# A change to a kernel

A Trainium2 kernel in raw Bass. Each change is traced through the code before it is run; then its result is given, and at the end why.

## The inputs

From the reference program:

~~~python
D_MODEL = 2048
BATCH = 1
SEQ = 256
DEPTH = 2
MIX_WIDTH = D_MODEL
EPS = 1e-6
BLOCK = 128
NEG = -1e30
SWA_WIDTH = MIX_WIDTH // 2
SWA_HEAD_DIM = 64
SWA_Q_HEADS = SWA_WIDTH // SWA_HEAD_DIM
SWA_KV_HEADS = 2
SWA_GROUP = SWA_Q_HEADS // SWA_KV_HEADS
WINDOW = 128
MLA_WIDTH = MIX_WIDTH - SWA_WIDTH
MLA_V_DIM = 128
MLA_HEADS = MLA_WIDTH // MLA_V_DIM
MLA_NOPE_DIM = 128
MLA_ROPE_DIM = 64
MLA_QK_DIM = MLA_NOPE_DIM + MLA_ROPE_DIM
Q_LORA_RANK = 384
KV_LORA_RANK = 256
ROPE_THETA = 10000.0
A_Q = SWA_Q_HEADS * SWA_HEAD_DIM
A_KV = SWA_KV_HEADS * SWA_HEAD_DIM
A_GATE = SWA_WIDTH
B_GATE = MLA_WIDTH
IN_WIDTH = A_Q + 2 * A_KV + A_GATE + Q_LORA_RANK + KV_LORA_RANK + MLA_ROPE_DIM + B_GATE
GRID_W = 64
CTX_LEN = 256
GLA_HEADS = 4
GLA_DK = 256
GLA_DV = 256
GLA_KEY_W = GLA_HEADS * GLA_DK
GLA_VAL_W = GLA_HEADS * GLA_DV
GLA_GATE_RANK = 16
GLA_TAU = 16.0
GLA_CHUNK = 64
CONV_W = D_MODEL // 2
CONV_K = 3
POOL_W = D_MODEL
POOL_WINDOWS = (2, 4, 8, 16)
LN_EPS = 1e-5
def setup_inputs(seed=0):
    out = dict(first_inputs(seed))
    for name, value in second_inputs(seed + 1).items():
        if name != "x":
            out[name + "_2"] = value
    return out
def setup_inputs(seed=0):
    import zlib
    import numpy as np
    out = dict(_drawn_inputs(seed))
    spreads = {}
    factors = {'attn_norm_g': 6.713,
     'swa_sinks': 3.79,
     'q_a_norm_g': 8.0,
     'kv_a_norm_g': 8.0,
     'final_norm_g': 2.761,
     'ctx_2': 6.278,
     'c_ctx_2': 8.0,
     'b_ada_2': 6.702,
     'w_gate_f_2': 8.0,
     'b_gate_f_2': 41.666,
     'w_gate_b_2': 8.0,
     'b_gate_b_2': 35.73,
     'gla_norm_w_2': 64.0,
     'pool_scale_2': 46.945}
    for name, (base, spread) in spreads.items():
        noise = np.random.default_rng([zlib.crc32(name.encode()), seed]).standard_normal(out[name].shape)
        drawn = base * np.exp(spread * noise) if base else spread * noise
        out[name] = jnp.asarray(drawn.astype(out[name].dtype))
    for name, factor in factors.items():
        out[name] = (out[name] * factor).astype(out[name].dtype)
    return out
~~~

## The kernel

This version passes the check below. Parts that the changes do not touch are left out, as marked.

~~~python
import concourse.bass as bass
from concourse import mybir
from contextlib import ExitStack
F32 = mybir.dt.float32
F32R = mybir.dt.float32r
ALU = mybir.AluOpType
ACT = mybir.ActivationFunctionType
AX = mybir.AxisListType
P = 128
TOK = 256
TT = TOK // P
D = 2048
KT = D // P
COLS = 512
KPB = 2
BLK = KPB * COLS
# ... lines 17 to 20 left out
DEPTH = 2
# ... lines 22 to 38 left out
GA, MIDQ, GB, MIDKV, OUTA, OUTB = 32, 48, 52, 68, 72, 88
G_GA, G_MIDQ, G_GB, G_MIDKV, G_OUTA, G_OUTB, G_LAYER = 4, 6, 9, 11, 15, 19, 23
G_BLOCK1 = DEPTH * G_LAYER
AH, AD = 16, 64
MH, MD, MR = 8, 128, 64
MLA_SCALE = float(MD + MR) ** -0.5
# ... lines 45 to 48 left out
def layer_turns(l):
    t = [("x", l, m) for m in (range(4, 8) if l else range(8))]
    t += [("k", l, 0), ("qa", l, 0)] + [("m", l, 0, w, j) for w in range(2) for j in range(2)]
    t += [("qa", l, c) for c in range(1, 4)] + [("lat", l, i) for i in range(3)]
# ... lines 53 to 60 left out
TURNS = [t for l in range(DEPTH) for t in layer_turns(l)] + [("x", DEPTH, m) for m in range(4, 8)]
TURN = {name: n + 1 for n, name in enumerate(TURNS)}
HIGHS = [t for t in TURNS if t[0] in ("x", "lat", "ya", "yb")]
HIGH = {name: n + 1 for n, name in enumerate(HIGHS)}
# ... lines 65 to 74 left out
def at(start, size):
    return slice(start, start + size) if isinstance(start, int) else bass.ds(start, size)
class Chain:
    def __init__(self, eng, sem):
        self.eng, self.sem, self.n, self.before = eng, sem, 0, 0
# ... lines 80 to 83 left out
def build(nc, A, out):
    ctx = ExitStack()
    with ctx:
# ... lines 87 to 104 left out
        stage = sb("stage", [P, RING, BLK])
        wh = sb("wh", [P, SPLITS, KPB, COLS], F32R)
        wl = sb("wl", [P, SPLITS, KPB, COLS], F32R)
        tailr = sb("tailr", [P, 2, COLS], F32R)
# ... lines 109 to 115 stand in the diff
        lxl = sb("lxl", [P, 5, TOK], F32R)
        pa = sb("pa", [P, 2304])
        tab = sb("tab", [P, 1152])
        ident = sb("ident", [P, P])
        ones = sb("ones", [P, P])
        ones_r = sb("ones_r", [P, P], F32R)
        L = [ps(f"L{b}", [P, TT, COLS]) for b in range(2)]
        TP = [ps(f"TP{b}", [P, 2, TOK]) for b in range(2)]
        AB = [ps(f"AB{b}", [P, COLS]) for b in range(2)]
        def ar(a, *shape):
            n = 1
            for s in shape:
                n *= s
            v = arena[:, a:a + n]
            if len(shape) == 2:
                v = v.rearrange("p (a b) -> p a b", a=shape[0])
            elif len(shape) == 3:
                v = v.rearrange("p (a b c) -> p a b c", a=shape[0], b=shape[1])
            return v
# ... lines 135 to 147 stand in the diff
        Kf, Vf = (Xf[:, 2048 * k:2048 * k + 2048].rearrange("p (t n) -> p t n", t=TT) for k in range(2))
        masks, shifts = tab[:, 0:896], tab[:, 896:1152]
        Tb = [pa[:, 512 * b:512 * b + 512].rearrange("p (a b) -> p a b", a=2) for b in range(2)]
        pr = [pa[:, 384 * b:384 * b + 384] for b in range(2)]
        pt = [pa[:, 768 + 384 * b:768 + 384 * b + 384] for b in range(2)]
        rt = [ar(8192 + 512 * b, 512).rearrange("p (t h r) -> p t h r", t=TT, h=8) for b in range(4)]
        def head_tile(first, rest, base, m):
            return first[:, m, :] if m < 4 else rest[:, (m - 4) // 2, base + TOK * (m % 2):base + TOK * (m % 2) + TOK]
# ... lines 156 to 159 left out
        def values_of(h):
            return AB[(h + 1) % 2][:, 384:512] if h < AH else AB[h % 2][:, 0:2 * MD]
# ... lines 162 to 173 left out
        tp_ready, xh_ready = sem("tp_ready"), sem("xh_ready")
# ... lines 175 to 188 left out
        def once(name):
            if name not in made:
                made[name] = sem(name)
            return made[name]
# ... lines 193 to 201 left out
        gate_split = [tailr[0:GK, 0, :], tailr[0:GK, 1, :], flat[0][0:GK, 768:1280], flat[0][0:GK, 0:512]]
# ... lines 203 to 212 left out
        def gate_sums(layer, half):
            high = flat[0][:, 0:1024] if half else tailr[:].rearrange("p a b -> p (a b)")
            return high, flat[1][:, 0:1024], macc[:, 1 - layer * half, :]
        ZT, gateT = ar(0, KT, TOK), ar(4096, KT, TOK)
        first_gate = ar(10240, TT, COLS)
# ... lines 218 to 226 left out
        def edge_pair(v, first, stride, b):
            v, a = pair_from(v, first, stride)
            return v[:, :, a:a + 513 - 2 * b:2 * b].rearrange("p w (n o) -> p w n o", o=1)\
                .to_broadcast([P, 2, TOK // b, b])
        block = ctx.enter_context(nc.Block())
        def split_hi(act, R, s):
            act.wait_ge(full[s], 16 * R + 16)
            act.wait_ge(split_free, 8 * R + s + 1)
            nc.scalar.activation(wh[:, s % SPLITS].rearrange("p a b -> p (a b)"), stage[:, s % RING, :],
                                 ACT.Copy).then_inc(hi_ready, 1)
# ... lines 237 to 245 left out
        def split_lo(dve, R, s):
            dve.wait_ge(hi_ready, 8 * R + s + 1)
            nc.vector.tensor_tensor(wl[:, s % SPLITS].rearrange("p a b -> p (a b)"), stage[:, s % RING, :],
                                    wh[:, s % SPLITS].rearrange("p a b -> p (a b)").bitcast(F32),
                                    ALU.subtract).then_inc(lo_ready, 1)
# ... lines 251 to 281 left out
        def products(dst, slot, k, kt, start, x=(xth, xtl), tiles=range(TT), width=COLS):
# ... lines 283 to 290 left out
        def high_products(dst, slot, kt, start, x=(xth, xtl), tiles=range(TT), width=COLS):
# ... lines 292 to 297 left out
        def low_products(dst, slot, kt, x=(xth, xtl), tiles=range(TT), width=COLS):
# ... lines 299 to 380 left out
        class Uses:
# ... lines 382 to 386 left out
            def hi(self):
                self.h += 1
                return self.h
        def bank_free(m):
            return tp_free[(m - 1) % 2]
        def turned(eng, m):
            eng.wait_ge(bank_free(m), (m + 1) // 2)
        def turn_in(pe, m, srcs, width=P):
            bank = TP[(m - 1) % 2]
# ... lines 396 to 400 left out
            last.then_inc(tp_ready, 1)
        def transposes(pe, u, srcs, width=P):
            turn_in(pe, u.take()[1], srcs, width)
        def turn_hi(act, link, m, dst, scale=None, bias=None):
            bank, n = TP[(m - 1) % 2], dst.shape[1]
            act.wait_ge(tp_ready, m)
            src = bank
            if bias is not None:
                T = Tb[(m - 1) % 2]
# ... lines 410 to 418 left out
            nc.scalar.activation(dst, src[:, 0:n, :], ACT.Copy).then_inc(xh_ready, 1)
        def turn_lo(dve, m, h, hi, lo, scaled, scale=None):
            src, n = (Tb if scaled else TP)[(m - 1) % 2], hi.shape[1]
            dve.wait_ge(xh_ready, h)
            if scale is not None:
# ... lines 424 to 426 left out
                ins.then_inc(bank_free(m), 1)
                return
            nc.vector.tensor_tensor(lo, src[:, 0:n, :], hi.bitcast(F32), ALU.subtract).then_inc(bank_free(m), 1)
# ... lines 430 to 450 left out
        def xt_act(act, u, link, groups, scale=None, bias=None):
# ... lines 452 to 467 left out
        def stats_dve(dve, e, ranges, src, dst, eps):
# ... lines 469 to 473 left out
            nc.vector.reciprocal(dst, dst).then_inc(st_rs, 1)
# ... lines 475 to 482 left out
        def weight_of(p):
# ... lines 484 to 491 left out
            half, g, m = (p - OUTA) // 16, (p - OUTA) % 16 // 4, p % 4
            return OUTA + 8 * g + 4 * half + m
        @block.sync
        def _(sp):
            x = A["x"][0].rearrange("(t p) n -> p t n", p=P)
            for l in range(DEPTH):
                for p in range(N_LAYER):
# ... lines 499 to 503 left out
                    if p == 16:
                        sp.wait_ge(st_sum, 2 * l + 1)
                        sp.dma_start(tail, A["w_tail"][l, :, :]).then_inc(tail_full, 16)
# ... lines 507 to 525 left out
        def mod_op(dve, l, i, o, both, half=0):
# ... lines 527 to 545 left out
        def mod_columns_from(src, which, layer, c, scale):
            nc.vector.scalar_tensor_tensor(out=mcols[:, which, at(c, 8)], in0=src, scalar=1.0 if scale else 0.0,
                                           in1=bcols[:, layer].rearrange("p a b -> p (a b)")[:, at(c, 8)],
                                           op0=ALU.add, op1=ALU.add).then_inc(mod_cols, 1)
        def mod_columns(dve, n, w, turns, which, layer, c, scale):
            if MOD_COLS[n] + w:
                dve.wait_ge(mod_cols, MOD_COLS[n] + w)
            for j, m in enumerate(turns):
                dve.wait_ge(tp_ready, m)
                nc.vector.tensor_reduce(msum[:, 4 * j:4 * j + 4], TP[(m - 1) % 2].rearrange("p a (c n) -> p (a c) n", n=P),
                                        AX.X, ALU.add).then_inc(bank_free(m), 1)
            for m in turns:
                turned(dve, m)
            mod_columns_from(msum, which, layer, c, scale)
        def mod_columns_odd(dve):
            dve.wait_ge(mod_summed, 1)
            mod_columns_from(AB[1][:, 384 + 8:392 + 8], 2, 1, 8, False)
        @block.gpsimd
        def _(pool):
# ... lines 565 to 567 left out
            def head_ready(hd):
# ... lines 569 to 576 left out
                c = slice(GD * hd, GD * hd + GD)
# ... lines 578 to 586 left out
            for cp, both in MOD_SEQ:
                for n in range(KT):
# ... lines 589 to 592 left out
                    if unit == MOD_UNITS:
                        for dst, src in others:
                            pool.dma_start(dst, src).then_inc(tables_loaded, 16)
# ... lines 596 to 598 left out
                    pool.dma_start(mstage[:, unit % MOD_UNITS, :].rearrange("p (c n) -> p c n", c=2),
                                   WM[n // KPB, :, 2 * cp:2 * cp + 2, COLS * k:COLS * k + COLS])\
# ... lines 601 to 603 left out
        def _(act):
# ... lines 605 to 611 left out
            hi = Slots(act, split_hi)
# ... lines 613 to 615 left out
            def turn_modulated(m, which):
                if m < SLOTS:
                    xt_act(act, u, link, ALL_KT[m:m + 1], scale=lambda kt: mcols[:, which, KT + kt:KT + kt + 1],
                           bias=lambda kt: mcols[:, which, kt:kt + 1])
            def turn(name, dst, scale=None, bias=None):
                turn_hi(act, link, TURN[name], dst, scale, bias)
# ... lines 622 to 629 left out
            def attention_layer(l):
                N0, G0, H0, e0 = N_LAYER * l, G_LAYER * l, HEADS * l, 2 * l
                def evac(g, bank, done, dst, scale, fn=ACT.Copy, width=COLS):
# ... lines 633 to 636 left out
                    for t in range(TT):
                        ins = nc.scalar.activation(dst(t), L[bank][:, t, 0:width], fn, scale=scale(t))
                    ins.then_inc(psum_free, 1)
                def evac_in(g, done, fn=ACT.Copy, bank=None):
                    width = NARROW if g == 1 else COLS
                    evac(g, (G0 + (g if bank is None else bank)) % 2, done, lambda t: PROJ[:, t, 512 * g:512 * g + width],
# ... lines 643 to 645 left out
                        act.wait_ge(st_rs, e0 + 2)
                    evac(g, (G0 + g) % 2, done, lambda t: PROJ[:, t, 512 + 512 * g:1024 + 512 * g], lambda t: rstd2[:, t:t + 1])
                def evac_kv(j):
                    if j == 0:
# ... lines 650 to 655 stand in the diff
                    act.wait_ge(ng_ready, H0 + h + 1)
                    for t in range(TT):
                        a, w = (0, 128) if t == 0 else (128, 256)
                        ins = nc.scalar.activation(pr[b][:, a:a + w], pr[b][:, a:a + w], ACT.Exp,
                                                   bias=ngm[:, 2 * b + t:2 * b + t + 1],
                                                   scale=1.0 if swa else MLA_SCALE,
# ... lines 662 to 666 left out
                def probs_turned(h):
                    m = TURN["t", l, h]
                    act.wait_ge(tp_ready, m)
                    nc.scalar.activation(pt[h % 2], TP[(m - 1) % 2].rearrange("p a b -> p (a b)")[:, 0:384],
                                         ACT.Copy).then_inc(bank_free(m), 1)
                if l == 0:
                    act.wait_ge(once("gcols_loaded"), 16)
                    for m in range(4):
                        turn_x(l, m)
                        hi()
                    act.wait_ge(c_loaded, 16)
                    nc.scalar.activation(scols[:], ccols[:], ACT.Silu).then_inc(silu_c, 1)
                for n in range(4, 36):
# ... lines 680 to 690 left out
                    hi()
                    if n == 11:
                        act.wait_ge(st_rs, e0 + 1)
                        act.wait_ge(tables_loaded, 16 * 4)
                    if n % 8 == 3 and n > 8:
                        evac_in((n - 11) // 8, n - 3)
# ... lines 697 to 703 stand in the diff
                    turn(("lat", l, i), kts(lxh, a, n), [gcols[:, l, KT + a + j:KT + a + j + 1] for j in range(n)])
                stats_act_root(act, rstd2, e0 + 1)
                probs(0)
                for h in range(AH):
                    if h == AH - 1:
                        turn(("ya", l, 0), kts(xth, 0))
                    if h == 2:
                        act.wait_ge(tail_full, 16 * l + 16)
                        nc.scalar.activation(tailh, tail, ACT.Copy).then_inc(once("tail_hi"), 1)
                    hi()
# ... lines 714 to 717 left out
                    if h == 14:
                        evac_in(7, MIDKV, bank=G_GB + 1)
# ... lines 720 to 724 left out
                    hi()
# ... lines 726 to 733 left out
                    if h == 10:
                        evac_in(6, GB + 8, ACT.Silu, bank=G_GB)
# ... lines 736 to 740 left out
                hi()
                evac_kv(3)
                hi()
                turn(("ya", l, 3), kts(xth, 6))
                hi()
                act.wait_ge(psum_free, G0 + G_GB + 2 + 2)
                nc.scalar.activation(PROJ[:, :, 3584:4096], PROJ[:, :, 3584:4096], ACT.Silu).then_inc(once("last_gate"), 1)
                hi()
                probs(AH)
                for m in range(MH):
                    h = AH + m
                    hi(2 if m < 4 else 1)
# ... lines 753 to 757 left out
                for n in range(18):
                    hi()
# ... lines 760 to 773 left out
            def evac_to(base, pair, tile):
                def evac(i, b):
                    for t in range(TT):
                        ins = nc.scalar.activation(arena[:, at(base + pair * i + tile * t + 512 * b, 512)], L[b][:, t, :], ACT.Copy)
                    ins.then_inc(psum_free, 1)
                return evac
            def low_rank_part(n):
                act.wait_ge(once("r_ready"), n)
                nc.scalar.activation(rank, AB[1][32:64, 0:TOK], ACT.Copy).then_inc(once("r_part"), 1)
            def low_rank_high(n):
                act.wait_ge(once("r_sum"), n)
                for a in (0, 64):
                    ins = nc.scalar.activation(rt_split[a:a + 32, :], rank, ACT.Copy)
                ins.then_inc(once("r_high"), 1)
            def gate_row_high(layer, half):
                act.wait_ge(mod_sum, mod_done(0, (11 if layer else 8) + half))
                if layer and not half:
                    act.wait_ge(once("gt_ready"), 4)
                high, _, acc = gate_sums(layer, half)
                nc.scalar.activation(high, acc, ACT.Copy).then_inc(once("gate_row_hi"), 1)
            nc.scalar.activation(ones_r[:], ones[:], ACT.Copy).then_inc(once("ones_rounded"), 1)
            evac_ctx = evac_to(0, 2048, 1024)
            def keep_x(c):
                cs = slice(COLS * c, COLS * c + COLS)
                act.dma_start(A["x_kept"][:, :, cs], X[:, :, cs]).then_inc(once("x_kept"), 16)
            for n in range(4, 36):
# ... lines 800 to 805 left out
                hi()
                if n == 12:
                    act.wait_ge(once("wr_loaded"), 16)
                    nc.scalar.activation(wr[:, :, 0:32], pa[:, 1024:1536].rearrange("p (a b) -> p a b", a=KT), ACT.Copy)\
# ... lines 810 to 818 left out
                if 24 <= n < 28:
                    c = n - 24
                    act.wait_ge(once("gate_w"), 64)
                    nc.scalar.activation(gate_split[c], gate_full[:, 512 * c:512 * c + 512], ACT.Copy)\
# ... lines 823 to 860 left out
            for m in range(16):
                n = 4 * (m // 8) + m % 4
                if m % 8 < 4:
# ... lines 864 to 868 left out
                    nc.scalar.activation(E, AB[n % 2][:, :], ACT.Exp, scale=1.0 / 16).then_inc(once("e_ready"), 1)
                else:
                    act.wait_ge(once("state_ready"), n + 1)
                    nc.scalar.activation(ar(4096 + 512 * n, 512), AB[n % 2][:, :], ACT.Copy).then_inc(once("state_done"), 1)
# ... lines 873 to 883 left out
            def decay_abs(hd):
                act.wait_ge(mod_cols, MOD_COLS[7])
                z_uses.clear()
                for d in range(2):
                    bank, m = u.take()
                    z_uses.append(m)
                    act.wait_ge(tp_ready, m)
# ... lines 891 to 921 left out
            for hd in range(GH):
# ... lines 923 to 936 left out
                for v, b in enumerate(LEVELS + [128]):
# ... lines 938 to 953 left out
                    if (hd, v) == (2, 6):
                        for m in z_uses:
                            act.wait_ge(tp_ready, m)
# ... lines 957 to 1002 left out
            def row_load(layer, name, offset):
                src = A["b_ada"][layer, 2 * D:3 * D] if name == "b_ada" else A[name][layer, :]
                act.dma_start(ar(offset, D), src.partition_broadcast(P))\
                    .then_inc(once(f"{name}_row"), 16)
            row_load(0, "b_ada", 4096)
            for c, dst in enumerate((ar(14336, 1024), pa[:, 1024:2048])):
                act.dma_start(dst, A["ln_b"][0, 1024 * c:1024 * c + 1024].partition_broadcast(P))\
                    .then_inc(once("ln_b_row0"), 16)
            evac_ga(1)
            def scaled(t):
                act.wait_ge(once("ln_nmr"), t + 1)
                for c in (2, 3):
                    x = X[:, t, COLS * c:COLS * c + COLS]
                    nc.scalar.activation(x, x, ACT.Identity, scale=rstd[:, t:t + 1], bias=nmr[:, t:t + 1])\
                        .then_inc(once("ln_second"), 1)
            def turn_quad(q, t):
                m = u.take()[1]
                bank, T = quad(m)
                act.wait_ge(tp_ready, m)
                for j in range(4):
                    kt = 4 * q + j
                    ins = nc.scalar.activation(T[:, P * j:P * j + P], bank[:, P * j:P * j + P], ACT.Identity,
                                               scale=mcols[:, 2, KT + kt:KT + kt + 1], bias=mcols[:, 2, kt:kt + 1])
                link(ins)
                nc.scalar.activation(quad_of(xth, q, t), T.rearrange("p (a b) -> p a b", a=4), ACT.Copy).then_inc(xh_ready, 1)
            for n in range(4, 33):
                if n == 32:
                    stats_act_root(act, rstd[:, 0:1], 2 * DEPTH + 2)
                hi()
# ... lines 1032 to 1040 left out
            hi()
            act.wait_ge(once("odd_cols"), 2)
            turn_quad(0, 0)
            hi()
            turn_quad(1, 0)
            stats_act_root(act, rstd[:, 1:2], 2 * DEPTH + 3)
            hi()
# ... lines 1048 to 1054 left out
            def evac_odd(r):
                slots_done(act, ODD + 8 * r + 8)
                bank = L[r % 2]
                for b in range(2):
                    if r == 0:
                        ins = nc.scalar.activation(first_gate[:, b, :], bank[:, b, :], ACT.Copy)
                    else:
                        kt = 4 * (ODD_ORDER[r] % 4) + 2 * b
                        ins = nc.scalar.activation((ZT if r < 5 else gateT)[:, kt:kt + 2, :], quarters(bank)[:, 2 * b:2 * b + 2, :],
                                                   ACT.Copy if r < 5 else ACT.Silu)
                ins.then_inc(psum_free, 1)
            def first_gate_turned():
                for i in range(2):
                    bank, m = u.take()
                    act.wait_ge(tp_ready, m)
                    nc.scalar.activation(gateT[:, 2 * i:2 * i + 2, :], bank[:, :, :], ACT.Silu).then_inc(bank_free(m), 1)
            def pooled_high(m):
                slots_done(act, ODD + 57 + m)
                act.wait_ge(once("pooled"), m // 2 + 1)
                nc.scalar.activation(kts(xth, 2 * m), ZT[:, 2 * m:2 * m + 2, :], ACT.Copy).then_inc(once("z_high"), 1)
            for n in range(4, 68):
                hi()
# ... lines 1077 to 1086 left out
            hi(4)
            for i in range(4):
                if i:
                    hi(2)
# ... lines 1091 to 1093 left out
                nc.scalar.activation(kts(xth, 4 * i, 4), ZT[:, 4 * i:4 * i + 4, :], ACT.Copy).then_inc(once("y_high"), 1)
# ... lines 1095 to 1097 left out
            hi(OUTO + 4 * SLOTS - hi.n)
# ... lines 1099 to 1101 left out
        def _(dve):
# ... lines 1103 to 1111 left out
            def turn(name, hi, low, scaled, scale=None):
                turn_lo(dve, TURN[name], HIGH[name], hi, low, scaled, scale)
            def turn_x(l, m):
                scale = [gcols[:, l, 2 * m + j:2 * m + j + 1] for j in range(2)] if l < DEPTH else None
                turn(("x", l, m), kts(xth, 2 * m), kts(xtl, 2 * m), l == DEPTH, scale)
            def turn_lat(l, i):
# ... lines 1118 to 1134 stand in the diff
            def attention_layer(l):
                N0, G0, H0, e0 = N_LAYER * l, G_LAYER * l, HEADS * l, 2 * l
                cos, sin = rope_t[:, 0], rope_t[:, 1]
                mods = iter([(1, o, True) for o in range(2 * KT)])
                def mod(k=1):
                    for _ in range(k):
                        mod_op(dve, l, *next(mods))
                def mod_unit(i, w):
                    mod_columns(dve, 2 * l + i, w, [TURN["m", l, i, w, j] for j in range(2)], 1 - w, 0, 8 * l + KT * i, i == 1)
                def rope_k():
# ... lines 1145 to 1151 stand in the diff
                    nc.vector.tensor_tensor(t1, x1, cos, ALU.mult)
                    nc.vector.tensor_tensor(t2, x2, sin, ALU.mult)
                    nc.vector.tensor_tensor(t3, x2, cos, ALU.mult)
                    link(nc.vector.tensor_tensor(t4, x1, sin, ALU.mult))
                    for j in range(2):
                        nc.vector.tensor_tensor(krr[:, :, j, 0:32], t1, t2, ALU.subtract)
# ... lines 1158 to 1160 left out
                def rope_q(step):
# ... lines 1162 to 1169 left out
                    elif step < 4:
                        nc.vector.tensor_tensor(rt[2][:, t], x2, cb, ALU.mult)
                        link(nc.vector.tensor_tensor(rt[3][:, t], x1, sbb, ALU.mult))
                    else:
                        nc.vector.tensor_tensor(x1, rt[0][:, t], rt[1][:, t], ALU.subtract)
# ... lines 1175 to 1177 left out
                def scores(h):
# ... lines 1179 to 1181 left out
                    link(nc.vector.scalar_tensor_tensor(out=pr[b], in0=D3 if swa else M3,
                                                        scalar=-SLOPES[h] if swa else 1.0,
                                                        in1=AB[b][:, 0:384], op0=ALU.mult, op1=ALU.add))
                    nc.vector.tensor_reduce(mx[:, 2 * b:2 * b + 1], pr[b][:, 0:128], AX.X, ALU.max)
                    link(nc.vector.tensor_reduce(mx[:, 2 * b + 1:2 * b + 2], pr[b][:, 128:384], AX.X, ALU.max))
                    if swa:
                        nc.vector.tensor_scalar(ngm[:, 2 * b:2 * b + 2], mx[:, 2 * b:2 * b + 2],
                                                sinks[:, l, h:h + 1], -1.0, ALU.max, ALU.mult).then_inc(ng_ready, 1)
# ... lines 1190 to 1195 stand in the diff
                    a, w = (2048 + AD * h, AD) if swa else (3072 + MD * (h - AH), MD)
                    if h in (0, 8):
                        dve.wait_ge(psum_free, G0 + G_GA + h // 8 + 1 + 2)
                    if h == AH:
# ... lines 1200 to 1214 left out
                def evac_add(half, g):
                    slots_done(dve, N0 + (OUTB if half else OUTA) + 4 * g + 4)
                    b = (G0 + (G_OUTB if half else G_OUTA) + g) % 2
                    for t in range(TT):
                        xs = X[:, t, COLS * g:COLS * g + COLS]
# ... lines 1220 to 1226 left out
                for n in range(4, 36):
# ... lines 1228 to 1231 left out
                    lo()
                    mod_op(dve, l, 0, n - 4, True)
                    if n == 28:
# ... lines 1235 to 1242 stand in the diff
                nc.vector.tensor_scalar(rstd2[:, 0:2], ss2[:, 0:2], 1.0 / 384, EPS, ALU.mult, ALU.add)
                nc.vector.tensor_scalar(rstd2[:, 2:4], ss2[:, 2:4], 1.0 / 256, EPS, ALU.mult, ALU.add).then_inc(st_ms, 1)
# ... lines 1245 to 1255 stand in the diff
                turn_lat(l, 1)
                turn_lat(l, 2)
                scores(0)
# ... lines 1259 to 1261 left out
                for h in range(AH):
# ... lines 1263 to 1272 left out
                    if h == 2:
                        dve.wait_ge(once("tail_hi"), l + 1)
                        nc.vector.tensor_tensor(taill, tail, tailh.bitcast(F32), ALU.subtract)\
# ... lines 1276 to 1281 left out
                copy_turned(("qr", l, 0), qrT[:, 0:2, :])
                copy_turned(("qr", l, 1), qrT[:, 2:4, :])
                lo()
                turn(("ya", l, 3), kts(xth, 6), kts(xtl, 6), False)
                copy_turned(("qn", l, 0), qkn_pair(qnT, PROJ, 512, 0))
                lo()
                copy_turned(("kn", l, 0), qkn_pair(knT, KV, 0, 0))
# ... lines 1289 to 1291 left out
                copy_turned(("qn", l, 1), qkn_pair(qnT, PROJ, 512, 1))
                copy_turned(("kn", l, 1), qkn_pair(knT, KV, 0, 1))
                lo()
                for m in range(MH):
# ... lines 1296 to 1301 left out
                    if m < 2:
                        copy_turned(("qn", l, 2 + m), qkn_pair(qnT, PROJ, 512, 2 + m))
                        copy_turned(("kn", l, 2 + m), qkn_pair(knT, KV, 0, 2 + m))
# ... lines 1305 to 1327 left out
            def mod_next(k):
                i = len(MOD_BLOCK1) + k // KT
                mod_op(dve, 0, i, k % KT, False, half=i % 2 if i < 8 else (i + 1) % 2)
# ... lines 1331 to 1336 left out
            def low_rank_sum(n):
                dve.wait_ge(once("r_part"), n)
                nc.vector.tensor_tensor(rank, AB[1][0:32, 0:TOK], rank, ALU.add).then_inc(once("r_sum"), 1)
            def gates_to_rows(n):
                dve.wait_ge(once("r_high"), n)
                nc.vector.tensor_tensor(rt_split[32:64, :], rank, rt_split[0:32, :].bitcast(F32), ALU.subtract)\
# ... lines 1343 to 1347 left out
            for n in range(4, 36):
# ... lines 1349 to 1360 left out
                if n == 12:
                    dve.wait_ge(once("wr_hi"), 1)
                    nc.vector.tensor_tensor(wr[:, :, 32:64], pa[:, 1024:1536].rearrange("p (a b) -> p a b", a=KT),
                                            wr[:, :, 0:32].bitcast(F32), ALU.subtract).then_inc(once("wr_ready"), 1)
# ... lines 1365 to 1387 left out
            for k in range(4):
# ... lines 1389 to 1392 left out
                nc.vector.tensor_tensor(LA, LA, LN, ALU.subtract).then_inc(once("la_ready"), 2)
# ... lines 1394 to 1417 left out
            def decay_logs(hd):
                dve.wait_ge(once("ln_ready"), 8 + 2 * hd + 2)
                for d in range(2):
                    bank, m = u.take()
                    dst = decays(hd)[:, 512 - 512 * d:1024 - 512 * d]
                    nc.vector.scalar_tensor_tensor(out=dst, in0=bank.rearrange("p a b -> p (a b)"), scalar=0.0, in1=dst,
                                                   op0=ALU.min, op1=ALU.subtract).then_inc(bank_free(m), 1)
            def gate_row_low(layer, half):
                high, low, acc = gate_sums(layer, half)
                dve.wait_ge(once("gate_row_hi"), 2 * layer + half + 1)
# ... lines 1428 to 1431 left out
                nc.vector.tensor_tensor(low, acc, high.bitcast(F32), ALU.subtract).then_inc(once("gate_row_lo"), 1)
# ... lines 1433 to 1448 left out
            for hd in range(GH):
# ... lines 1450 to 1453 left out
                for dst, sc in ((QT, GD ** -0.5), (KTt, 1.0)):
                    bank, m = u.take()
                    dve.wait_ge(tp_ready, m)
                    nc.vector.tensor_scalar(dst, bank.rearrange("p a b -> p (a b)"), sc, None, ALU.mult).then_inc(bank_free(m), 1)
# ... lines 1458 to 1466 left out
                def masked(v):
                    k = 9 * hd + v
                    bank = AB[(v + 1) % 2][:, 0:256].rearrange("p (j i) -> p j i", j=TT)
                    dve.wait_ge(once("lv_ready"), 8 * hd + v + 1)
                    dve.wait_ge(added, k + 1)
                    if v < len(LEVELS):
                        mk = masks[:, P * v:P * v + P].bitcast(mybir.dt.uint32).rearrange("p (a n) -> p a n", a=1)
                        nc.vector.copy_predicated(ATd, mk.to_broadcast([P, TT, P]), bank).then_inc(added, 1)
                    else:
                        nc.vector.tensor_copy(ATo, bank).then_inc(added, 1)
# ... lines 1477 to 1546 left out
            def tap(c, k):
# ... lines 1548 to 1553 left out
                dst = a_x[:, :, cs] if k == 0 else Vf[:, :, cs] if k == 2 else centre
                w = cw[k][:, cs].rearrange("p (t n) -> p t n", t=1).to_broadcast([P, TT, 512])
                nc.vector.tensor_tensor(dst, a_c[:, :, cs], w, ALU.mult).then_inc(once("tapped"), 1)
            def conv_sum(n):
# ... lines 1558 to 1560 left out
                nc.vector.tensor_tensor(centre[:, t, :], AB[n % 2][:, :], centre[:, t, :], ALU.add).then_inc(once("shift_read"), 1)
# ... lines 1562 to 1594 left out
            def gate_rows(layer, half):
# ... lines 1596 to 1600 left out
                dve.wait_ge(once("gt_done"), 4 * layer + 2 * half + 2)
# ... lines 1602 to 1631 left out
            def odd_columns():
                dve.wait_ge(once("ln_cols"), 32)
                dve.wait_ge(mod_cols, MOD_COLS[8])
                scale, shift = mcols[:, 2, KT:2 * KT], mcols[:, 2, 0:KT]
                link(nc.vector.tensor_tensor(lcols[:, 1, :], lcols[:, 1, :], scale, ALU.mult))
                nc.vector.tensor_tensor(shift, shift, lcols[:, 1, :], ALU.add).then_inc(once("odd_cols"), 1)
                nc.vector.tensor_tensor(scale, scale, lcols[:, 0, :], ALU.mult).then_inc(once("odd_cols"), 1)
# ... lines 1639 to 1651 left out
            def last_norm(t):
# ... lines 1653 to 1656 left out
                for c in range(2):
                    nc.vector.scalar_tensor_tensor(out=x[c], in0=x[c], scalar=moments[:, t, 0:1], in1=ar(12288 + 1024 * c, 1024),
                                                   op0=ALU.subtract, op1=ALU.mult).then_inc(once("x_last"), 1)
# ... lines 1660 to 1671 left out
            def turn_quad(q, t):
                T = quad(u.take()[1])[1]
                dve.wait_ge(xh_ready, u.hi())
                nc.vector.tensor_tensor(quad_of(xtl, q, t), T.rearrange("p (a b) -> p a b", a=4),
                                        quad_of(xth, q, t).bitcast(F32), ALU.subtract).then_inc(bank_free(u.n), 1)
# ... lines 1677 to 1714 left out
            def pool_rows(g, step):
# ... lines 1716 to 1718 left out
                if g == 0:
# ... lines 1720 to 1723 left out
                    else:
                        nc.vector.tensor_tensor(tokens[:, :, 0:64], tokens[:, :, 0:64], tokens[:, :, 0:64], ALU.subtract)
                        nc.vector.scalar_tensor_tensor(out=tokens[:, :, 64:256], in0=near, scalar=0.5, in1=tokens[:, :, 64:256],
                                                       op0=ALU.mult, op1=ALU.subtract).then_inc(once("pooled"), 1)
# ... lines 1728 to 1795 left out
            for g in range(4):
# ... lines 1797 to 1800 left out
                elif g:
# ... lines 1802 to 1815 left out
        def _(pe):
            u = Uses()
            pe.wait_ge(k_ready, 1)
            def warm(n):
                for _ in range(n):
                    nc.tensor.matmul(AB[0][:, 0:P], ones[:], ones[:], start=True, stop=True)
# ... lines 1822 to 1825 left out
            def turn_sums(l, i, w, turns):
                pe.wait_ge(mod_sum, mod_done(l, i + 1))
                for j, m in enumerate(turns):
                    turned(pe, m - 2)
                    for c in range(4):
                        a = 512 * j + P * c
                        last = nc.tensor.transpose(TP[(m - 1) % 2][:, c // 2, P * (c % 2):P * (c % 2) + P], macc[:, w, a:a + P], ident[:])
                    last.then_inc(tp_ready, 1)
            def odd_columns():
                pe.wait_ge(mod_sum, mod_done(0, 10))
                for j in range(8):
                    last = nc.tensor.matmul(AB[1][:, 392 + j:393 + j], macc[:, 0, P * j:P * j + P], ones[:, 0:1], start=True, stop=True)
# ... lines 1838 to 1840 left out
            def turn(name, srcs):
                turn_in(pe, TURN[name], srcs)
            def turn_rows(name, src, kt, n=2):
                turn(name, [lambda t, a=P * (kt + j): src[:, t, a:a + P] for j in range(n)])
            def turn_x(l, m):
                if l == 0:
                    pe.wait_ge(x_loaded[m // 2] if m else once("x_first"), 16)
                elif l == DEPTH:
# ... lines 1849 to 1852 left out
            def attention_layer(l):
                N0, G0, H0 = N_LAYER * l, G_LAYER * l, HEADS * l
                lx = lxh, lxl
                def step(p):
                    n = N0 + p
                    if p < GB and p >= MIDQ:
# ... lines 1859 to 1861 left out
                        elif i == 2:
# ... lines 1863 to 1868 left out
                        else:
# ... lines 1870 to 1874 left out
                            for t in range(TT):
                                xh, xl = (v[:, 2, t * P:t * P + P] for v in lx)
                                for a, b in ((xh, tailh), (xh, taill), (xl, tailh)):
# ... lines 1878 to 1880 left out
                    elif MIDKV <= p < OUTA:
                        slot(pe, n, G0 + G_MIDKV + p - MIDKV, 3, True, lx)
                    elif p >= OUTA:
                        half, g, m = (p - OUTA) // 16, (p - OUTA) % 16 // 4, p % 4
                        if g == 0:
                            turned(pe, TURN["yb" if half else "ya", l, m])
                        slot(pe, n, G0 + (G_OUTB if half else G_OUTA) + g, 8 * half + 2 * m, m == 0)
                    else:
                        q = p if p < MIDQ else p - GB
                        slot(pe, n, G0 + (0 if p < MIDQ else G_GB) + q // SLOTS, KPB * (q % SLOTS), q % SLOTS == 0,
                             width=NARROW if p // SLOTS == 1 else COLS)
                def first_slot():
# ... lines 1893 to 1899 left out
                    turned(pe, TURN["x", 0, 0])
# ... lines 1901 to 1908 left out
                def scores(h):
# ... lines 1910 to 1912 left out
                    if h >= AH:
                        pe.wait_ge(o_done, H0 + max(AH, h - 1))
                        for name in ("qn", "kn"):
                            turned(pe, TURN[name, l, (h - AH) // 2])
# ... lines 1917 to 1923 stand in the diff
                            last = nc.tensor.matmul(AB[b][:, o], qrT[:, m % 4, qs], krT[:, m // 4, keys], start=False, stop=True)
                    last.then_inc(s_ready, 1)
                def turn_probs(h):
                    m = TURN["t", l, h]
                    turned(pe, m - 2)
                    pe.wait_ge(p_ready, H0 + h + 1)
                    flat = TP[(m - 1) % 2].rearrange("p a b -> p (a b)")
                    for j in range(3):
                        last = nc.tensor.transpose(flat[:, j * P:j * P + P], pr[h % 2][:, j * P:j * P + P], ident[:])
                    last.then_inc(tp_ready, 1)
                def values(h):
                    b = h % 2
                    turned(pe, TURN["t", l, h])
                    if h < AH:
                        a, w, V = 384 + AD * (h // 8), AD, PROJ
# ... lines 1939 to 1949 left out
                for m in range(SLOTS):
# ... lines 1951 to 1954 left out
                    else:
                        turned(pe, TURN["x", l, m])
# ... lines 1957 to 1965 left out
                def turn_qa(c):
                    turn_rows(("qa", l, c), PROJ, 8 + 2 * c)
# ... lines 1968 to 1972 left out
                def turn_unit(i, w):
                    turn_sums(l, i, w, [TURN["m", l, i, w, j] for j in range(2)])
# ... lines 1975 to 1985 left out
                turned(pe, TURN["qa", l, 2])
                turned(pe, TURN["qa", l, 3])
# ... lines 1988 to 2020 left out
                turned(pe, TURN["qr", l, 0])
                turned(pe, TURN["qr", l, 1])
# ... lines 2023 to 2051 left out
            def modulation_gate(layer, half):
                high, low, _ = gate_sums(layer, half)
                pe.wait_ge(once("gate_row_lo"), 2 * layer + half + 1)
                for c in range(2):
# ... lines 2056 to 2059 left out
                    nc.tensor.matmul(AB[c][:, :], ones_r[:], low[:, cs], start=False, stop=True).then_inc(once("gt_ready"), 1)
# ... lines 2061 to 2135 left out
            def head_gates(hd):
                for d in range(2):
                    bank, m = u.take()
# ... lines 2139 to 2144 left out
                    last.then_inc(tp_ready, 1)
# ... lines 2146 to 2166 left out
            for hd in range(GH):
# ... lines 2168 to 2177 left out
                for v in range(8):
                    bank = AB[(v + 1) % 2]
# ... lines 2180 to 2183 left out
                    qs, ks = QKv[v % 2]
# ... lines 2185 to 2237 left out
            def turn_quad(q, t):
# ... lines 2239 to 2244 left out
                last.then_inc(tp_ready, 1)
# ... lines 2246 to 2342 left out
def kernel(**inputs):
# ... lines 2344 to 2348 left out
    for l in range(DEPTH):
        w = a["w_in"][l]
        qa, ka, va, ga, cq, ckv, kr, gb = np.split(w, [1024, 1152, 1280, 2304, 2688, 2944, 3008], axis=1)
        pad = np.zeros((D, 64), w.dtype)
        qa = qa.reshape(D, 2, 8, AD).transpose(0, 2, 1, 3).reshape(D, AH * AD)
# ... lines 2354 to 2399 left out
~~~

## The check

Each version is built for the chip and then run in the instruction-level simulator with its race detector on. The run must end, and the outputs must be finite and agree with the reference within bounds. A version can fail by a data race, a semaphore race, a deadlock, NaN or inf, wrong values, a read of memory that it has not written, or a refusal by the build. The simulator fills memory that was never written with NaN and refuses most reads of bytes that still belong to an earlier tile. The race detector takes semaphore waits and drains, with what follows from them, as order. Queue order serves between TensorE's matmuls and transposes, except in the row-tile case below; on another engine it does not order a compute instruction's write after an earlier compute instruction's read, whatever the distance. It also counts as data races, when nothing orders them, two engines on one PSUM bank and 32-partition quadrant, reads included; two matmuls from different row tiles of one tiling mode into one bank and quadrant; and two Pool instructions in which different Q7 cores both read or both write the same 16 partitions, the cores being counted from each operand's start partition. A wait on an engine's compute instruction covers its earlier compute instructions. Most reads of SBUF or PSUM bytes last written under another tensor's name are refused, padding included.

## Change 1, to the kernel above

~~~diff
--- before.py
+++ after.py
@@ -109,7 +109,9 @@
         xth = sb("xth", [P, KT, TOK], F32R)
         xtl = sb("xtl", [P, KT, TOK], F32R)
         X = sb("X", [P, TT, D])
+        heads_at = nc.sbuf_base + 4 * 10240
         arena = sb("arena", [P, 15360])
+        heads = nc.alloc_sbuf_tensor_at("heads", [P, 20, TOK], F32R, offset=heads_at)
         mstage = sb("mstage", [P, MOD_UNITS, 2 * COLS])
         macc = sb("macc", [P, 2, 2 * COLS])
         lxh = sb("lxh", [P, 5, TOK], F32R)
@@ -135,13 +137,15 @@
         PROJ = ar(0, TT, 4096)
         KV = ar(8192, TT, 2048)
         TB = 12288
-        qaT, kaT = ar(TB, 8, TOK), ar(TB + 2048, 2, TOK)
+        queries = [heads[:, 8 * g:8 * g + 8, :] for g in range(2)]
+        keys_hi, keys_lo = heads[:, 16:18, :], heads[:, 18:20, :]
+        HALF = [slice(0, 64), slice(64, 128)]
         qnT, knT = ar(TB, 4, TOK), ar(TB + 1024, 4, TOK)
         qrT = ar(TB + 2048, 4, TOK)
         krT = pa[:, 1792:2304].rearrange("p (a b) -> p a b", a=2)
         krr = pa[:, 1536:1792].rearrange("p (t j r) -> p t j r", t=TT, j=2)
         JUNK = 8192
-        tail, tailh, taill = ar(8192 + 2048, COLS), tailr[:, 0, :], tailr[:, 1, :]
+        tail, tailh, taill = ar(8192 + 1536, COLS), tailr[:, 0, :], tailr[:, 1, :]
         D3, M3 = tab[:, 0:384], tab[:, 384:768]
         rope_t = tab[:, 768:896].rearrange("p (k t r) -> p k t r", k=2, t=TT)
         Xf = X.rearrange("p t n -> p (t n)")
@@ -650,6 +654,13 @@
                         act.wait_ge(qr_ready, l + 1)
                     evac(j, (G0 + G_MIDKV + j) % 2, MIDKV + j + 1, lambda t: KV[:, t, 512 * j:512 * j + 512],
                          lambda t: rstd2[:, 2 + t:3 + t])
+                def queries_high(c):
+                    m = TURN["qa", l, c]
+                    act.wait_ge(tp_ready, m)
+                    for g in range(2):
+                        ins = nc.scalar.activation(queries[g][HALF[g], 2 * c:2 * c + 2, :], TP[(m - 1) % 2][HALF[g], :, :], ACT.Copy,
+                                                   scale=AD ** -0.5)
+                    ins.then_inc(once("queries_high"), 1)
                 def probs(h):
                     b = h % 2
                     swa = h < AH
@@ -697,7 +708,17 @@
                 act.wait_ge(psum_free, G0 + R_QKV + 2)
                 stats_act_sum(act, [(PROJ[:, t, 512:896], ss2[:, t:t + 1], 384) for t in range(TT)]
                               + [(PROJ[:, t, 0:256], ss2[:, 2 + t:3 + t], 256) for t in range(TT)], e0 + 1, JUNK)
-                hi(5)
+                hi(2)
+                m = TURN["k", l, 0]
+                act.wait_ge(tp_ready, m)
+                for g in range(2):
+                    for rows in HALF:
+                        ins = nc.scalar.activation(keys_hi[rows, g, :], TP[(m - 1) % 2][HALF[g], 0, :], ACT.Copy)
+                ins.then_inc(once("keys_high"), 1)
+                queries_high(0)
+                hi(3)
+                for c in range(1, 4):
+                    queries_high(c)
                 for i, (a, n) in enumerate(LAT_KT):
                     if i == 1:
                         hi()
@@ -1118,17 +1139,16 @@
                 a, n = LAT_KT[i]
                 turn(("lat", l, i), kts(lxh, a, n), kts(lxl, a, n), False,
                      [gcols[:, l, KT + a + j:KT + a + j + 1] for j in range(n)])
-            def copy_turned(name, dst, scale=None):
+            def copy_turned(name, dst):
                 m = TURN[name]
                 bank = TP[(m - 1) % 2]
                 dve.wait_ge(tp_ready, m)
                 if name[0] == "k":
-                    for j, keys in enumerate(dst):
-                        for half in range(2):
-                            p = slice(64 * half, 64 * half + 64)
-                            ins = nc.vector.tensor_copy(keys[p, half, :], bank[p, j, :])
-                elif scale:
-                    ins = nc.vector.tensor_scalar(dst, bank[:, :, :], scale, None, ALU.mult)
+                    dve.wait_ge(once("keys_high"), name[1] + 1)
+                    for half, p in enumerate(HALF):
+                        nc.vector.tensor_copy(krT[p, half, :], bank[p, 1, :])
+                    for half, p in enumerate(HALF):
+                        ins = nc.vector.tensor_tensor(keys_lo[p, half, :], bank[p, 0, :], keys_hi[p, half, :].bitcast(F32), ALU.subtract)
                 else:
                     ins = nc.vector.tensor_copy(dst, bank[:, :, :])
                 ins.then_inc(bank_free(m), 1)
@@ -1145,7 +1165,7 @@
                     dve.wait_ge(psum_free, G0 + 2 + 2)
                     x1, x2 = PROJ[:, :, 896:928], PROJ[:, :, 928:960]
                     t1, t2, t3, t4 = (ar(TB + 64 * k, TT, 32) for k in range(4))
-                    for keys in (kaT, krT):
+                    for keys in (keys_lo.bitcast(F32), krT):
                         for half in range(2):
                             ins = nc.vector.memset(keys[64 - 64 * half:128 - 64 * half, half, :], 0.0)
                     ins.then_inc(once("keys_zeroed"), 1)
@@ -1190,6 +1210,14 @@
                     else:
                         nc.vector.tensor_scalar(ngm[:, 2 * b:2 * b + 2], mx[:, 2 * b:2 * b + 2], -MLA_SCALE,
                                                 None, ALU.mult).then_inc(ng_ready, 1)
+                def queries_low(c):
+                    m = TURN["qa", l, c]
+                    dve.wait_ge(once("queries_high"), 4 * l + c + 1)
+                    for g in range(2):
+                        q = queries[g][:, 2 * c:2 * c + 2, :]
+                        ins = nc.vector.scalar_tensor_tensor(out=q[HALF[1 - g]], in0=TP[(m - 1) % 2][HALF[g], :, :], scalar=AD ** -0.5,
+                                                             in1=q[HALF[g]].bitcast(F32), op0=ALU.mult, op1=ALU.subtract)
+                    ins.then_inc(bank_free(m), 1)
                 def outputs(h):
                     b = h % 2
                     swa = h < AH
@@ -1235,8 +1263,8 @@
                         rope_k()
                 lo()
                 dve.wait_ge(once("keys_zeroed"), l + 1)
-                copy_turned(("k", l, 0), (kaT, krT))
-                copy_turned(("qa", l, 0), qaT[:, 0:2, :], AD ** -0.5)
+                copy_turned(("k", l, 0), krT)
+                queries_low(0)
                 lo()
                 mod_unit(0, 0)
                 dve.wait_ge(st_sum, e0 + 2)
@@ -1245,11 +1273,11 @@
                 lo()
                 mod_unit(0, 1)
                 lo()
-                copy_turned(("qa", l, 1), qaT[:, 2:4, :], AD ** -0.5)
-                copy_turned(("qa", l, 2), qaT[:, 4:6, :], AD ** -0.5)
+                queries_low(1)
+                queries_low(2)
                 mod()
                 lo()
-                copy_turned(("qa", l, 3), qaT[:, 6:8, :], AD ** -0.5)
+                queries_low(3)
                 turn_lat(l, 0)
                 mod()
                 lo()
@@ -1917,7 +1945,9 @@
                     for q, keys, o in ((0, slice(0, P), slice(0, P)), (1, slice(0, TOK), slice(P, 384))):
                         qs = slice(q * P, q * P + P)
                         if h < AH:
-                            last = nc.tensor.matmul(AB[b][:, o], qaT[:, h % 8, qs], kaT[:, h // 8, keys], start=True, stop=True)
+                            q = queries[h // 8][:, h % 8, qs]
+                            nc.tensor.matmul(AB[b][:, o], q, keys_hi[:, h // 8, keys], start=True, stop=False)
+                            last = nc.tensor.matmul(AB[b][:, o], q, keys_lo[:, h // 8, keys], start=False, stop=True)
                         else:
                             m = h - AH
                             nc.tensor.matmul(AB[b][:, o], qn(m)[:, qs], kn(m)[:, keys], start=True, stop=False)
~~~

### Trace

1. Hunks in order.
- Allocation: a new tensor `heads` [P, 20, TOK] F32R is placed at arena float 10240. It aliases `arena`.
- Views: `queries`, `keys_hi`, `keys_lo` and `HALF` replace `qaT` and `kaT`. `tail` moves from 10240 to 9728.
- ACT `queries_high`: reads TP, writes `queries[g][HALF[g]]`, increments `queries_high`.
- ACT order: `hi(5)` becomes `hi(2)`, four `keys_hi` copies (`keys_high`), `queries_high(0)`, `hi(3)`, `queries_high(1..3)`.
- DVE `copy_turned`: the "k" case waits on `keys_high`, copies `krT`, writes `keys_lo`.
- `rope_k`: memsets `keys_lo.bitcast(F32)` in place of `kaT`.
- DVE `queries_low`: a `scalar_tensor_tensor` from TP and `q` into the other half, increments `bank_free`.
- Call sites: `queries_low(0..3)`.
- PE `scores`: two float32r matmuls per output range of `AB[b]`.

2. Space and layout. `heads` is 20 × 256 = 5120 floats, and 10240 + 5120 = 15360, the end of `arena`. `queries[0]` is floats 10240..12288, `queries[1]` is 12288..14336, `keys_hi` is 14336..14848, `keys_lo` is 14848..15360. `tail` is now 9728..10240 and ends where `heads` begins. The `sb` helper is left out, so whether `nc.sbuf_base` equals the arena's start cannot be read. `rt[3]` = `ar(8192 + 1536, 512)` is also 9728..10240. `tail` is last read at `h == 2`, and `tail_hi` plus DVE waits come before `rope_q`. The start of `rope_q` and its call are in left-out lines.

3. Arithmetic. For group g, rows `HALF[g]` of `q` hold the high part of the scaled query and rows `HALF[1-g]` the low part. `keys_hi[rows, g]` holds key group g on both halves, so the first matmul gives (qh + ql)·kh. `keys_lo[p, half]` is nonzero only on rows `HALF[half]`, since the memset zeroes `keys[64 - 64*half:128 - 64*half, half]`. The second matmul gives qh·kl. The sum is the score without ql·kl, which is of second order in the rounding. The scale 0.125 is a power of two, so `in0*scale - in1` is the exact remainder.

4. Operand legality. In `queries_low`, `in0` is PSUM at partition 64g, `in1` is SBUF at 64g, `out` is SBUF at 64(1-g). There is one PSUM input and one SBUF input, so neither the two-PSUM rule nor the comparison of SBUF start partitions in the Trainium skill, "VectorE: DVE Perf Modes", is touched. The kernel already has `rt_split[32:64, :]` written from inputs at other partitions and ACT copies from `AB[1][32:64]`, which shows the form builds at 32 partitions; for 64 partitions the Trainium skill does not say. Does a float32r matmul input need a rounding producer? `keys_lo.bitcast(F32)` is written by an F32 memset and then read as F32R. The value is zero, and the builder's handling of this is not visible, so nothing rests on it.

5. PSUM groups. For o = 0:128, `start=True` then `start=False`; then o = 128:384 the same. The second `start=True` clears the bank's bits after the first group is complete, matmuls finishing in program order. `values_of(h)` uses `AB[(h + 1) % 2][:, 384:512]`, on the same queue, and no group is interleaved inside these four matmuls.

6. PSUM bank sharing, turn "k" (number m). ACT waits `tp_ready >= m`, reads the bank four times, increments `keys_high` on the last. DVE waits `keys_high >= l + 1` before its first bank read. The last DVE instruction increments `bank_free(m)`. Closed by `dve.wait_ge(once("keys_high"), name[1] + 1)`. For "qa": ACT increments once per c, giving 1..4 in layer 0 and 5..8 in layer 1, and DVE waits `4 * l + c + 1`. The counts match.

7. Deadlock? Turn order is k, qa0, four "m", qa1..3, lat. ACT: `hi(2)`, keys, qa0, `hi(3)`, qa1..3. DVE: `lo()`, k, `queries_low(0)`, `lo`, `mod_unit(0,0)`, stats, `lo`, `mod_unit(0,1)`, `lo`, `queries_low(1)`, `(2)`, `lo`, `(3)`. ACT has issued all five `hi` before qa1, and DVE needs four `lo` before `queries_low(1)`. qa3 needs qa1's bank freed by `queries_low(1)`, which needs only ACT's qa1. ACT's second `hi` must be possible before turn k is consumed; that depends on `split_free` from PE lines left out. ACT also runs `stats_act_sum` ahead, and DVE waits `st_sum` only after `queries_low(0)`. No cycle shows in printed lines.

8. `rope_k` temporaries against `queries[1]`. `t1..t4` are `ar(TB + 64*k, TT, 32)`, floats 12288..12544 on all 128 partitions. DVE writes them, then reads them into `krr`. ACT now writes `queries[1][64:128, 0:2]`, floats 12288..12800, after `tp_ready` for qa0. PE's turn k transposes `krr`, so it waits on the last `krr` write, which covers the earlier reads of t1..t4. ACT waits for that turn. Ordered through `act.wait_ge(tp_ready, m)`.

9. Names. `queries`: ACT writes half g, DVE the other half, for all c, so every byte is under `heads` before PE reads. PE waits `turned(pe, TURN["qa", l, 2])` and `3`, on DVE's `bank_free`, which follows ACT's increments. `keys_hi` is fully written by four copies; `keys_lo` by the memsets and subtracts, disjoint partitions. Later `arena` readers such as `qnT`, `knT`, `qrT` and `KV` are rewritten before use in the passing code. `qrT` covers 14336..15360.

10. `queries[0]` against `KV`. `KV = ar(8192, TT, 2048)`: t = 1 is 10240..12288, exactly `queries[0]`. `evac_kv(j)` writes `KV[:, 1, 512j:512j+512]`, that is query slots 2j and 2j+1 of group 0, read by `scores(h)` for h = 2j, 2j+1 < 8. Are these writes after those reads? ACT's program order gives the timing: `evac_in(7, MIDKV, ...)` sits at `h == 14`, and `evac_kv(0)` comes after it. `evac_kv(0)` waits on `qr_ready` and slot MIDKV + 1, and `evac_kv(3)` stands after the h loop. ACT has by then run `probs` for h ≥ 8, each behind `ng_ready`, behind `s_ready` of PE's scores. Group 0's reads are covered.

11. Layer 1 writes of `heads` against layer 0 reads of `KV`, `qnT`, `knT`, `qrT`. ACT's new writes follow `tp_ready` of layer 1 turns, which PE issues after all layer 0 score and value matmuls; the wait covers the earlier PE instructions. The memset on `keys_lo` occupies 14848..15360, where `kaT` was 14336..14848; both lie in `qrT`, and `dve.wait_ge(psum_free, G0 + 2 + 2)` follows layer 1 matmuls.

12. `tail` and `JUNK`. The DMA waits `st_sum >= 2l + 1`, the first statistics. The second `stats_act_sum` writes JUNK at 8192 with widths 384 and 256. Four separate ranges would total 1280 floats, ending at 9472, below 9728. The first statistics precede the DMA. In layer 1, 9728..10240 is `KV[:, 0, 1536:2048]`, read by layer 0 PE work, which precedes layer 1's X and so `st_sum` 3. `rt[3]` writes by DVE follow DVE's own `taill` read of `tail`; queue order does not order that. `rope_q` operates on `PROJ` after the MIDQ evacuations, which need the tail matmuls, which wait for `taill`. A `psum_free` wait there would cover it; lines 1162 to 1169 are left out.

13. Weighing. No printed line gives a certain fault. The riskiest accesses are `evac_kv` over `queries[0]`, closed by ACT's `ng_ready` waits, and `rt[3]` over `tail`, closed by the data dependence through the MIDQ slots. Open risks are the builder's treatment of the F32 memset and the unseen PE order. The forecast is a pass.

Verdict before the run: it passes the check (chance of passing: 62 in 100).

### Result

The version passed the check. It also gave the right result on a Trainium2 chip.

## Why change 1 passed

A near version failed with a data race:

~~~text
PsumBankConflict: PSUM bank conflict (core 0): DVE READ(TP0) and the earlier Activation READ(TP0) both use PSUM bank 4, partitions 0-31, and nothing orders them: the earlier instruction is Activation instruction #76 and engine DVE is only synchronized with Activation instructions through #73.
Prior Instruction I-1443 : ACT Activation out=[dt.float32r@heads_49_set+331776:[[5120, 64], [1, 256]]] in=[dt.float32@TP0_set:[[512, 64], [1, 256]], 0, 1, 0] func=ActivationFunctionType.Copy 
Current Instruction I-4202 : DVE TensorCopy wait:S[tp_ready]>=9 out=[dt.float32@pa_set+1792:[[2304, 64], [1, 256]]] in=[dt.float32@TP0_set+256:[[512, 64], [1, 256]]] 
~~~

From that version to this one:

~~~diff
--- before.py
+++ after.py
@@ -1145,7 +1145,7 @@
                 dve.wait_ge(tp_ready, m)
                 if name[0] == "k":
+                    dve.wait_ge(once("keys_high"), name[1] + 1)
                     for half, p in enumerate(HALF):
                         nc.vector.tensor_copy(krT[p, half, :], bank[p, 1, :])
-                    dve.wait_ge(once("keys_high"), name[1] + 1)
                     for half, p in enumerate(HALF):
                         ins = nc.vector.tensor_tensor(keys_lo[p, half, :], bank[p, 0, :], keys_hi[p, half, :].bitcast(F32), ALU.subtract)
~~~

The most exposed place was the PSUM bank of turn `("k", l, 0)`. Before the change only DVE read it; the change adds four ACT copies into `keys_hi` from `TP[(m - 1) % 2]`, so two engines read one bank. The check counts that as a race, reads included, and the Trainium skill, "PSUM — Partial Sum Buffer", states that a ScalarE read overlapping a VectorE read on one bank and quadrant raises a collision error even on disjoint columns, with mostly wrong data for the readers.

The line that orders them is `dve.wait_ge(once("keys_high"), name[1] + 1)`, placed ahead of the `krT` copies. The increment sits on the last ACT copy and covers the earlier three.

In the near version that wait stood after `nc.vector.tensor_copy(krT[p, half, :], bank[p, 1, :])`. The message names that pair: I-4202, a DVE copy into `pa_set+1792` from `TP0_set+256`, waiting only on `tp_ready>=9`, against I-1443, an ACT copy into `heads_49_set+331776`. That offset is 64 × 5120 + 4096, so `keys_hi[64:128, 0]`, read from columns 0..255. The columns differ but the bank and partitions 0-31 are shared. Before the change, `tp_ready` alone sufficed because DVE was the only reader.

The `qa` turns are ordered likewise by `dve.wait_ge(once("queries_high"), 4 * l + c + 1)`. A chip run of the near version: not run.

The trace in hindsight. The forecast was right. Step 6 decided it: it named the `keys_high` wait as standing before DVE's first bank read, the exact line whose position separates the near version from this one. Step 13 ranked `evac_kv` over `queries[0]` and `rt[3]` over `tail` as riskiest, not the shared TP bank. Steps 2, 7, 10 and 12 rested partly on left-out lines; step 4 leaned on the passing code's 32-partition form. The result settles these doubts for this build: the placement of `heads`, the 64-partition cross-half write, the F32 memset on `keys_lo`, the PE order and `rt[3]` over `tail`. The chip run also gave the right result.

To carry over. When a change adds a ScalarE reader, meant to go first, to a PSUM bank that VectorE already reads, check that a wait on the new reader's last instruction stands before VectorE's first access to that bank and quadrant, including accesses to other columns that need none of its data.
